# A change to a kernel

A Trainium2 kernel in raw Bass. Each change is traced through the code before it is run; then its result is given, and at the end why.

## The inputs

From the reference program:

~~~python
D_MODEL = 1024
BATCH = 1
SEQ = 1024
DEPTH = 2
DEC_BATCH = 8
DEC_SEQ = 8
PAST_LEN = 1024
PAGE_SIZE = 128
N_MIXERS = 2
N_A = (DEPTH + 1) // 2
N_B = DEPTH // 2
RW_HEAD = 64
RW_HEADS = D_MODEL // RW_HEAD
RW_DECAY_LORA = 64
RW_AAA_LORA = 64
RW_GATE_LORA = 160
RW_GN_EPS = 64e-5
ATT_GROUPS = ((128, 1), (512, 4), (2048, 16))
N_GROUPS = 3
ATT_HEADS = 8
ATT_HEAD_DIM = 64
ATT_WIDTH = ATT_HEADS * ATT_HEAD_DIM
ATT_SCALE = ATT_HEAD_DIM ** -0.5
ROT_DIM = ATT_HEAD_DIM // 4
ROPE_THETA = 500000.0
D_FF = 2816
CONV_W = 3
NORM_EPS = 1e-6
F32 = jnp.float32
kernel_name = 'hybrid_rwkv7_dilated_swa_convffn_step'
_drawn_inputs = setup_inputs
def setup_inputs(seed: int = 0) -> dict:
    key = jax.random.key(seed)
    ks = iter(jax.random.split(key, 64))
    nrm = lambda shape, scale=1.0: jax.random.normal(next(ks), shape, F32) * scale
    D = D_MODEL
    H, N = RW_HEADS, RW_HEAD
    F2 = 2 * D_FF
    wl = [min(w, PAST_LEN) for (w, _) in ATT_GROUPS]
    kvshape = lambda L: (N_B, DEC_BATCH, L, 2, ATT_HEADS, ATT_HEAD_DIM)
    return {
        'x_prompt': nrm((BATCH, SEQ, D)),
        'x_sample': nrm((DEC_BATCH, DEC_SEQ, D)),
        'state_shift': nrm((N_A, DEC_BATCH, D)),
        'state_wkv': nrm((N_A, DEC_BATCH, H, N, N), 0.3),
        'cache_kv_w128': nrm(kvshape(wl[0])),
        'cache_kv_w512': nrm(kvshape(wl[1])),
        'cache_kv_w2048': nrm(kvshape(wl[2])),
        'state_conv': nrm((DEPTH, DEC_BATCH, CONV_W - 1, F2)),
        'norm_g': 1.0 + nrm((DEPTH, 4, D), 0.05),
        'rw_mu': jax.random.uniform(next(ks), (N_A, 6, D), F32),
        'rw_wr': nrm((N_A, D, D), D ** -0.5),
        'rw_wk': nrm((N_A, D, D), D ** -0.5),
        'rw_wv': nrm((N_A, D, D), D ** -0.5),
        'rw_wo': nrm((N_A, D, D), D ** -0.5),
        'rw_w0': nrm((N_A, D), 0.5),
        'rw_w1': nrm((N_A, D, RW_DECAY_LORA), D ** -0.5),
        'rw_w2': nrm((N_A, RW_DECAY_LORA, D), 0.3 * RW_DECAY_LORA ** -0.5),
        'rw_a0': nrm((N_A, D), 0.5),
        'rw_a1': nrm((N_A, D, RW_AAA_LORA), D ** -0.5),
        'rw_a2': nrm((N_A, RW_AAA_LORA, D), 0.3 * RW_AAA_LORA ** -0.5),
        'rw_g1': nrm((N_A, D, RW_GATE_LORA), D ** -0.5),
        'rw_g2': nrm((N_A, RW_GATE_LORA, D), RW_GATE_LORA ** -0.5),
        'rw_kk': 0.85 + nrm((N_A, D), 0.05),
        'rw_ka': 1.0 + nrm((N_A, D), 0.05),
        'rw_rk': nrm((N_A, H, N), 0.1),
        'rw_lnx_g': 1.0 + nrm((N_A, D), 0.05),
        'rw_lnx_b': nrm((N_A, D), 0.02),
        'at_wqkv': nrm((N_B, D, 3 * N_GROUPS * ATT_WIDTH), D ** -0.5),
        'at_wo': nrm((N_B, ATT_WIDTH, D), ATT_WIDTH ** -0.5),
        'ff_wup': nrm((DEPTH, D, F2), D ** -0.5),
        'ff_conv_w': nrm((DEPTH, CONV_W, F2), CONV_W ** -0.5),
        'ff_conv_b': nrm((DEPTH, F2), 0.02),
        'ff_wdown': nrm((DEPTH, D_FF, D), D_FF ** -0.5),
    }
def setup_inputs(seed=0):
    import zlib
    import numpy as np
    out = dict(_drawn_inputs(seed))
    spreads = {}
    factors = {}
    for name, (base, spread) in spreads.items():
        noise = np.random.default_rng([zlib.crc32(name.encode()), seed]).standard_normal(out[name].shape)
        drawn = base * np.exp(spread * noise) if base else spread * noise
        out[name] = __import__('jax').numpy.asarray(drawn.astype(out[name].dtype))
    for name, factor in factors.items():
        out[name] = (out[name] * factor).astype(out[name].dtype)
    return out
~~~

## The kernel

This version passes the check below. Parts that the changes do not touch are left out, as marked.

~~~python
from contextlib import ExitStack
import numpy as np
import concourse.bass as bass
from concourse import mybir
F32 = mybir.dt.float32
ACT = mybir.ActivationFunctionType
ALU = mybir.AluOpType
AX = mybir.AxisListType
D, SEQ, NB, NS = 1024, 1024, 8, 8
P = 128
KT = D // P
T = SEQ + NB * NS
DFF = 2816
FT = DFF // P
PAIRS, HD, C = D // 128, 64, 64
# ... lines 16 to 22 left out
TB = [(0, 384), (384, 384), (768, 320)]
# ... lines 24 to 37 left out
        self.ps = ctx.enter_context(nc.psum_tensor("ps", [P, 8, 512], F32))
# ... lines 39 to 61 left out
def rmsnorm(m, gain, src):
# ... lines 63 to 66 left out
    with ExitStack() as ctx:
# ... lines 68 to 71 left out
        def _(act):
# ... lines 73 to 77 left out
            for b, (t0, n) in enumerate(TB):
                act.activation(rs[:, 0, t0:t0 + n], m.ps[:, b, 0:n], ACT.Sqrt,
                               bias=m.eps[:, 0:1], scale=1.0 / D).then_inc(rooted, 1)
        @block.tensor
        def _(pe):
            for k in range(KT):
                pe.wait_ge(squared, KT * u + k + 1)
                for b, (t0, n) in enumerate(TB):
# ... lines 86 to 89 left out
        def _(dve):
            for b, (t0, n) in enumerate(TB):
# ... lines 92 to 98 left out
def tail(m, a, layer, src, kt, weights, mixed, reload=None):
    nc = m.nc
    PADW = SEQ + 2 + NB * (NS + 2)
    NBLK = len(TB)
# ... lines 103 to 109 left out
    at = {u: n + 1 for n, u in enumerate(ups)}
    with ExitStack() as ctx:
        sem = lambda n: ctx.enter_context(nc.semaphore(f"t{layer}_{n}"))
        wo_first, wo_rest = sem("wo_first"), sem("wo_rest")
        xin = sem("xin") if reload is not None else None
# ... lines 115 to 119 left out
        y_out = sem("y_out") if g_next is None else None
# ... lines 121 to 124 left out
        wot = m.big[:, KT * T:KT * T + KT * kt * P].rearrange("p (n k c) -> p n k c", n=KT, c=P)
# ... lines 126 to 134 left out
        BW = TB[0][1]
# ... lines 136 to 139 left out
        SQ, ACC, TMP = zip(buffers(m.big, 17 * T), buffers(m.tmp, 0))
        ROOT = [[m.small[:, 12 * p + 6 * n:12 * p + 6 * n + 3] for n in range(2)] for p in range(2)]
        RINV = [[m.small[:, 12 * p + 6 * n + 3:12 * p + 6 * n + 6] for n in range(2)] for p in range(2)]
        norms = [2, 2 if g_next is not None else 1]
        subs = lambda b: [(j * P, min(P, TB[b][1] - j * P)) for j in range((TB[b][1] + P - 1) // P)]
# ... lines 145 to 150 left out
        def _(sp):
            sp.dma_start(wot[:, 0], weights[0]).then_inc(wo_first, 16)
            sp.dma_start(wot[:, 1:KT], weights[1:KT].rearrange("n p k c -> p n k c")).then_inc(wo_rest, 16)
            if reload is not None:
# ... lines 155 to 159 left out
            for f in range(FT):
                s = f % 2
                for q in range(2):
                    if f >= 2:
                        sp.wait_ge(up, at[f - 2, q, 2])
# ... lines 165 to 169 left out
            sp.wait_ge(up, at[FT - 2, 1, 2])
            sp.dma_start(wdt[0][:, 0:16, :], a["wdown"][layer, 0, :, 0:16, :]).then_inc(wd_head, 16)
            keep_rows(FT - 2)
            sp.wait_ge(up, at[FT - 1, 0, 2])
            sp.dma_start(wdt[0][:, 16:FT, :], a["wdown"][layer, 0, :, 16:FT, :]).then_inc(wd_last, 16)
            keep_rows(FT - 1)
            sp.wait_ge(up, at[FT - 1, 1, 2])
# ... lines 177 to 181 left out
            if g_next is None:
                for b, (t0, n) in enumerate(TB):
# ... lines 184 to 189 left out
        def _(pe):
# ... lines 191 to 204 left out
            def mixer(b, k):
                u = KT * b + k
                t0, n = TB[b]
# ... lines 208 to 211 left out
                for c in range(kt):
                    mm = pe.matmul(m.ps[:, u % 6, 0:n], wot[:, k, c, :], src[:, c, t0:t0 + n], start=(c == 0), stop=(c == kt - 1))
# ... lines 214 to 225 left out
            def expand(f, q, b):
                t0, n = TB[b]
                pe.wait_ge(wup[f % 2][q], 16 * (f // 2 + 1))
                if f:
                    pe.wait_ge(padded, at[f - 1, q, b])
                elif b < 2:
# ... lines 232 to 248 left out
            for b, (t0, n) in enumerate(TB):
                for k in range(KT):
# ... lines 251 to 254 left out
                    elif u % 2:
# ... lines 256 to 281 left out
        def _(act):
            def square(p, n, b, k, x):
                w = TB[b][1]
                if k == 0:
# ... lines 286 to 289 left out
                    dst = ACC[p][n][:, b % 2 if n == 0 else 0, 0:w]
                else:
# ... lines 292 to 294 left out
                    dst = SQ[p][n][:, slot(n, b, k), 0:w]
                return act.activation(dst, x, ACT.Square)
            def root(p, n, b):
                act.wait_ge(stat, count(p, n, b))
                act.activation(ROOT[p][n], m.ps[:, 6, 0:3], ACT.Sqrt, bias=m.eps[:, 0:1], scale=1.0 / D).then_inc(rooted, 1)
            def take(p, b, k):
                u = KT * b + k
                t0, n = TB[b]
                act.wait_ge(product, NU * p + u + 1)
                out = mixed if p == 0 else m.H
                act.activation(out[:, k, t0:t0 + n], m.ps[:, u % 6, 0:n], ACT.Copy)
                square(p, 0, b, k, m.ps[:, u % 6, 0:n]).then_inc(taken, 1)
            def squares(p, b):
                t0, n = TB[b]
# ... lines 309 to 323 left out
            for s in range(4):
                act.activation(hp[:, s, 0:2], m.ident[:, 0:2], ACT.Copy, scale=0.0)
            for n, (f, q, b) in enumerate(ups):
# ... lines 327 to 330 left out
                t0, w = TB[b]
                row = hp[:, 2 * (f % 2) + q, :]
                if b == 0:
# ... lines 334 to 336 left out
                    act.activation(pview(row)[:, :, 0:2],
                                   vec[:, f % 2, 8 + 16 * q:24 + 16 * q].rearrange("p (b s) -> p b s", b=NB), ACT.Copy)
                act.wait_ge(up, at[f, q, b])
                ps = m.ps[:, 3 * q + b, 0:w]
                if b < 2:
                    act.activation(row[:, 2 + t0:2 + t0 + w], ps, ACT.Copy).then_inc(padded, 1)
                else:
                    act.activation(row[:, 2 + t0:2 + SEQ], ps[:, 0:SEQ - t0], ACT.Copy)
                    act.activation(pview(row)[:, :, 2:2 + NS], ps[:, SEQ - t0:w].rearrange("p (b s) -> p b s", b=NB),
                                   ACT.Copy).then_inc(padded, 1)
# ... lines 347 to 356 left out
        def _(dve):
            def add_up(p, n, b, k):
                w = TB[b][1]
# ... lines 360 to 366 left out
            def residual(p, b, x, gain):
                t0, w = TB[b]
# ... lines 369 to 380 left out
            def normed(p, b, gain):
                t0, w = TB[b]
# ... lines 383 to 412 left out
            for f in range(FT):
                s = f % 2
                gate = hid[:, f, :]
# ... lines 416 to 418 left out
                for q, dst in enumerate((gate, cval)):
                    row = hp[:, 2 * s + q, :]
                    dve.wait_ge(padded, at[f, q, 2])
# ... lines 422 to 426 left out
                    parts = ((dst[:, 0:SEQ], lambda j: row[:, j:j + SEQ]), (sview(dst), lambda j: pview(row)[:, :, j:j + NS]))
# ... lines 428 to 436 left out
                dve.tensor_tensor(gate, gate, cval, ALU.mult).then_inc(hidden, 1)
# ... lines 438 to 440 left out
        def _(pool):
            for p in range(2):
                for b, (t0, w) in enumerate(TB):
                    if (p, b) == (0, 0) and reload is not None:
# ... lines 445 to 452 left out
def rwkv_inputs(m, a, scratch):
# ... lines 454 to 456 left out
    NU = 3 * PAIRS
    with ExitStack() as ctx:
# ... lines 459 to 465 left out
        lora = tiles(m.big, 16 * T, 3, T)
# ... lines 467 to 470 left out
        prev = tiles(m.tmp, KT * L1 + 48, KT, NB)
# ... lines 472 to 474 left out
        def _(sp):
            sp.dma_start(mu, a["mu"]).then_inc(params, 16)
            sp.dma_start(prev, a["shiftT"]).then_inc(params, 16)
# ... lines 478 to 500 left out
        def _(dve):
# ... lines 502 to 504 left out
            for k in range(KT):
# ... lines 506 to 508 left out
                ins = dve.tensor_tensor(xs[:, :, 0], prev[:, k, :], hs[:, :, 0], ALU.subtract)
# ... lines 510 to 518 left out
        def _(pe):
            u = 0
            for j, cols in enumerate(((0, 64), (64, 128), (128, 256), (256, 288))):
# ... lines 522 to 525 left out
                for b, (t0, n) in enumerate(TB):
# ... lines 527 to 535 left out
            for j in range(3):
                with pe.Fori(0, PAIRS // 2) as i:
                    for s in range(2):
                        pe.wait_ge(wload[s], i * 16 + (16 + 64 * j))
                        pe.wait_ge(mixed, 32 + 8 * j)
                        for b, (t0, n) in enumerate(TB):
# ... lines 542 to 548 left out
        def _(act):
            for j, (tile, lo, rows, func) in enumerate(((0, 0, 64, ACT.Tanh), (0, 64, 64, ACT.Copy),
                                                        (1, 0, 128, ACT.Sigmoid), (2, 0, 32, ACT.Sigmoid))):
                for b, (t0, n) in enumerate(TB):
                    act.wait_ge(product, 3 * j + b + 1)
                    act.activation(lora[lo:lo + rows, tile, t0:t0 + n], m.ps[lo:lo + rows, 3 * (j % 2) + b, 0:n],
                                   func).then_inc(copied, 1)
            with act.Fori(0, NU // 2) as i:
                for s in range(2):
                    for b, (t0, n) in enumerate(TB):
                        act.wait_ge(product, i * 6 + (12 + 3 * s + b + 1))
                        act.activation(stage[:, s, t0:t0 + n], m.ps[:, 3 * s + b, 0:n], ACT.Copy).then_inc(copied, 1)
def rwkv_core(m, a, scratch):
    nc = m.nc
    G3 = [(0, 6), (6, 12), (12, NCH)]
# ... lines 564 to 570 stand in the diff
                                                  (i, "x2"), (i, "y2")]
# ... lines 572 to 592 stand in the diff
    def numbered(first, before, after, end):
        order = list(first)
        for i in range(PAIRS):
            order += [(i - 1, n) for n in before if i] + [(i, n) for n in after[0]]
# ... lines 597 to 601 left out
    with ExitStack() as ctx:
        sem = lambda n: ctx.enter_context(nc.semaphore(f"rw_{n}"))
        ld_r = [sem(f"load_r{n}") for n in range(2)]
        consts, zeroed, ld_k, ld_v, ld_w, ld_g, ld_s, out_s = (
            sem(n) for n in ("consts", "zeroed", "load_k", "load_v", "load_lora", "load_gate", "load_state",
                             "state_out"))
        full, outd, outa, yfull, ytaken, am = (
# ... lines 609 to 615 left out
        V, G, Kk, SG, A, LS, EP, EI, B, K = (row(m.big, n) for n in (0, 1, 2, 3, 4, 5, 6, 7, 8, 9))
        YT, SQ = row(m.big, 10), row(m.big, 11)
# ... lines 618 to 622 left out
        lora = tiles(m.big, 16 * T, 3, T)
# ... lines 624 to 637 left out
        lw = small(2 * P).rearrange("p (n j) -> p n j", n=2)
        lg = small(2 * P).rearrange("p (n j) -> p n j", n=2)
        pv = small(8 * PAIRS).rearrange("p (i n) -> p i n", i=PAIRS)
# ... lines 641 to 646 left out
        PW0, PA0, PKK, PKA, PRK, PLG, PLB = range(7)
        col = lambda i, j: pv[:, i, j:j + 1]
        bc = lambda ap, n: ap.unsqueeze(1).broadcast_to([ap.shape[0], n, ap.shape[1]])
        halves = ((0, 64), (64, 128))
        heads = (slice(0, 64), slice(64, 128))
        EVENTS = ("q0", "diff", "rkr", "inv", "ready")
        def prepared(i, event):
            return 5 * i + EVENTS.index(event) + 1
        def bank(i, st, g, c0=0, c1=None):
            n = G3[g][1] - G3[g][0] if c1 is None else c1
# ... lines 657 to 662 stand in the diff
            who, before = TAKEN[i, st]
            eng.wait_ge({"d": outd, "a": outa, "y": ytaken}[who], before + g + 1)
        block = ctx.enter_context(nc.Block())
        @block.sync
        def _(sp):
            def fetch(dst, n, signal):
                sp.dma_start(dst, scratch[n]).then_inc(signal, 16)
            sp.dma_start(lw, a["lw2"][0, :, 0:2, :]).then_inc(ld_w, 16)
            sp.dma_start(pv, a["pv"].rearrange("i p n -> p i n")).then_inc(consts, 16)
            fetch(Kk, PAIRS, ld_k)
            for t, n in ((reset, "c_reset"), (ms, "c_masks"), (two, "c_two"), (bones, "c_bones"),
                         (mean64, "c_mean64"), (rowb, "c_rowb")):
                sp.dma_start(t, a[n]).then_inc(consts, 16)
            for lo, hi in halves:
                sp.dma_start(lm[lo:hi], a["c_level"][lo:hi, :, lo:hi]).then_inc(consts, 16)
            fetch(Rt[0], 0, ld_r[0])
# ... lines 679 to 685 stand in the diff
                    sp.wait_ge(prep_d, prepared(i, "ready"))
                    fetch(Kk, PAIRS + i + 1, ld_k)
                    if i:
# ... lines 689 to 695 stand in the diff
                sp.dma_start(lg, a["lw2"][i, :, 2:4, :]).then_inc(ld_g, 16)
                if i:
                    sp.wait_ge(std, (i - 1) * 17 + 17)
                    sp.dma_start(a["o_state"][i - 1], sout).then_inc(out_s, 16)
                    sp.dma_start(sbc, a["s0c"][i]).then_inc(ld_s, 16)
                if i < LAST:
                    wait_full(sp, i, "vt", 2)
                    fetch(V, 2 * PAIRS + i + 1, ld_v)
            sp.wait_ge(std, LAST * 17 + 17)
            sp.dma_start(a["o_state"][LAST], sout).then_inc(out_s, 16)
            sp.wait_ge(out_s, 16 * PAIRS)
        @block.gpsimd
        def _(pool):
            pool.memset(qm, 0.0).then_inc(zeroed, 1)
            pool.wait_ge(consts, 9 * 16)
            for i in range(PAIRS):
                for g, (c0, c1) in enumerate(G3):
                    wait_taken(pool, i, "at", g)
                    pool.tensor_tensor(AMc[:, c0:c1, :], ATc[:, c0:c1, :], bc(lm[:, 0, :], c1 - c0), ALU.mult).then_inc(am, 1)
                pool.wait_ge(acts, ACTS[i, "U"])
                pool.tensor_tensor(um, bc(Us, NB), rowb.unsqueeze(2).broadcast_to([P, NB, HD]), ALU.mult)
                pool.tensor_tensor(vm, bc(VTc[:, SC, :], NB), rowb.unsqueeze(2).broadcast_to([P, NB, HD]),
# ... lines 718 to 728 stand in the diff
            def roots(j):
                act.wait_ge(small_ps, SUMS[j, "keys"])
                act.activation(rootk, m.ps[:, 6, 0:18], ACT.Sqrt).then_inc(acts, 1)
            def powers(j):
                act.wait_ge(prep_d, prepared(j, "diff"))
                act.activation(EP, LS, ACT.Exp, scale=-DEC)
                act.activation(SG, SG, ACT.Exp, scale=-DEC)
            def inverse_powers(j):
                wait_full(act, j, "bonus", 2)
                act.activation(EI, LS, ACT.Exp, scale=DEC)
                act.drain()
                act.activation(pend[j % 2][:, 0:PC], EP[:, C - 1:SEQ:C], ACT.Copy)
                act.activation(pend[j % 2][:, PC:PC + NB], EP[:, SEQ + NS - 1:T:NS], ACT.Copy).then_inc(acts, 1)
            def out(i, st, dst, scale=1.0):
                for g, (c0, c1) in enumerate(G3):
                    wait_full(act, i, st, g)
                    act.activation(dst[:, c0:c1, :], bank(i, st, g), ACT.Copy, scale=scale).then_inc(outa, 1)
            def take_y(i, g):
                t0, n = TB[g]
                act.wait_ge(yfull, 3 * i + g + 1)
                act.activation(YT[:, t0:t0 + n], flat(i, "Y", g), ACT.Copy).then_inc(ytaken, 1)
            def deviations(i):
                wait_taken(act, i, "mean", 2)
                act.activation(SQ, YT, ACT.Square).then_inc(acts, 1)
            def deviation_roots(i):
# ... lines 754 to 772 stand in the diff
                if i:
                    deviations(i - 1)
                out(i, "bt", BTc)
                if i:
                    deviation_roots(i - 1)
                out(i, "kt", KTc)
                out(i, "vt", VTc)
                act.wait_ge(prep_d, prepared(i, "ready"))
                dst = qm.rearrange("p (b x) -> p b x", x=C + NS)[:, :, 0:NS]
                act.activation(dst, Qt[i % 2][:, SEQ:T].rearrange("p (b s) -> p b s", b=NB), ACT.Copy).then_inc(acts, 1)
                out(i, "qt", QTc)
                if ahead:
                    squares(ahead)
                out(i, "bv", BVc)
# ... lines 787 to 790 left out
                if ahead:
                    inverse_powers(ahead)
                out(i, "G", Gc, scale=-1.0)
                act.wait_ge(small_ps, SUMS[i, "U"])
# ... lines 795 to 810 stand in the diff
        @block.vector
        def _(dve):
            def normal_key(j):
# ... lines 814 to 825 stand in the diff
            def bonus_terms(j):
                dve.wait_ge(ld_r[j % 2], 16 * (j // 2 + 1))
                dve.drain()
                dve.scalar_tensor_tensor(out=EI, in0=Rt[j % 2], scalar=col(j, PRK), in1=Kk, op0=ALU.mult,
# ... lines 830 to 835 left out
            def unit_keys(j):
                for g, (t0, n) in enumerate(TB):
                    wait_full(dve, j, "kn", g)
                    dve.tensor_tensor(Qt[j % 2][:, t0:t0 + n], Qt[j % 2][:, t0:t0 + n], flat(j, "kn", g), ALU.mult).then_inc(outd, 1)
            def bonuses(j):
                dve.wait_ge(ld_v, 16 * (j + 1))
                for g, (t0, n) in enumerate(TB):
                    wait_full(dve, j, "bonus", g)
                    dve.tensor_tensor(BB[j % 2][:, t0:t0 + n], V[:, t0:t0 + n], flat(j, "bonus", g), ALU.mult).then_inc(outd, 1)
            def scale_a(j):
                wait_taken(dve, j, "kn", 2)
                dve.tensor_tensor(A, A, Qt[j % 2], ALU.mult)
# ... lines 848 to 850 left out
            def scale_q(j):
                dve.tensor_tensor(Qt[j % 2], Qt[j % 2], SG, ALU.mult)
            def scale_b(j):
                dve.drain()
                dve.tensor_tensor(B, A, EI, ALU.mult)
# ... lines 856 to 860 left out
            def mask(i, st, which, dst):
                for g, (c0, c1) in enumerate(G3):
                    wait_full(dve, i, st, g)
                    for s0, s1, sampled in split(g):
                        ins = dve.tensor_tensor(dst[:, s0:s1, :], bank(i, st, g, s0 - c0, s1 - c0),
                                                bc(ms[:, which + 2 * sampled, :], s1 - s0), ALU.mult)
                    ins.then_inc(outd, 1)
            def center(i):
                for g, (t0, n) in enumerate(TB):
                    wait_full(dve, i, "mean", g)
                    dve.tensor_tensor(YT[:, t0:t0 + n], YT[:, t0:t0 + n], flat(i, "mean", g), ALU.subtract).then_inc(outd, 1)
# ... lines 872 to 880 left out
            def finish(i):
                for g, (t0, n) in enumerate(TB):
                    wait_full(dve, i, "vn", g)
                    dve.scalar_tensor_tensor(out=YT[:, t0:t0 + n], in0=YT[:, t0:t0 + n], scalar=col(i, PLG), in1=flat(i, "vn", g),
                                             op0=ALU.mult, op1=ALU.mult).then_inc(outd, 1)
                dve.drain()
                dve.scalar_tensor_tensor(out=YT, in0=YT, scalar=col(i, PLB), in1=BB[i % 2], op0=ALU.add, op1=ALU.add)
                wait_taken(dve, i, "g", 2)
                dve.drain()
                dve.tensor_tensor(m.H[:, i, :], YT, G, ALU.mult).then_inc(done, 1)
# ... lines 891 to 894 left out
            def update(i, st, dst):
                for g, (c0, c1) in enumerate(G3):
                    wait_full(dve, i, st, g)
                    dve.tensor_tensor(dst[:, c0:c1, :], dst[:, c0:c1, :], bank(i, st, g), ALU.subtract).then_inc(outd, 1)
# ... lines 899 to 913 left out
            for i in range(PAIRS):
                ahead = i + 1 if i < LAST else None
                mask(i, "at", 0, ATc)
# ... lines 917 to 936 left out
                    dve.tensor_tensor(Xc[:, c0:c1, :], bc(two, c1 - c0), bank(i, "t0", g), ALU.subtract).then_inc(outd, 1)
# ... lines 938 to 991 left out
                for c in range(1, PC):
                    dve.wait_ge(stp, i * 16 + c)
                    dst = Sc[:, c, :] if c < PC - 1 else sout[:, 8, :]
                    dve.scalar_tensor_tensor(out=dst, in0=m.ps[:, 6 + c % 2, 0:HD], scalar=pend[i % 2][:, c:c + 1],
                                             in1=Nc[:, c, :], op0=ALU.mult, op1=ALU.add).then_inc(std, 1)
            center(LAST)
            sample_state(LAST)
            inverse_deviations(LAST)
            finish(LAST)
        @block.tensor
# ... lines 1002 to 1022 stand in the diff
                    mm = pe.matmul(m.ps[:, bank_, 2 * j:2 * j + 2], src[:, t0:t0 + P], bones[:, 0:P:64], start=True, stop=True)
                mm.then_inc(small_ps, 1)
            def spread(i, st, inv):
                for g in range(3):
                    free(i, st, g)
                    for j in range(3 * g, 3 * g + 3):
                        rows = slice(0, P) if j < 8 else slice(64, P)
                        for h, r in enumerate(heads):
                            mm = pe.matmul(m.ps[r, 3 * SLOT[i, st] + g, (j - 3 * g) * P:(j - 3 * g) * P + (P if j < 8 else 64)],
                                           inv[rows, 2 * j + h:2 * j + h + 1].broadcast_to([P if j < 8 else 64, 64]),
                                           m.ident[rows, rows], start=True, stop=True)
                    mm.then_inc(full, 1)
# ... lines 1035 to 1039 left out
            def key_norms(j):
                pe.wait_ge(prep_d, prepared(j, "inv"))
                spread(j, "kn", invk)
            def bonus(j):
                pe.wait_ge(prep_d, prepared(j, "rkr"))
                for g in range(3):
                    project(j, "bonus", g, [(bones, EI)])
            def means(i):
                for g in range(3):
                    wait_taken(pe, i, "Y", g)
                    project(i, "mean", g, [(mean64, YT)])
# ... lines 1051 to 1056 left out
            def chunks(i, st, parts, before=None, last=NCH):
                for g, (c0, c1) in enumerate(G3):
                    free(i, st, g)
                    if before is not None:
                        before(g)
                    for c in range(c0, min(c1, last)):
                        for q, (lhs, rhs) in enumerate(parts):
                            for r in heads:
                                mm = pe.matmul(m.ps[r, 3 * SLOT[i, st] + g, (c - c0) * C:(c - c0 + 1) * C], lhs[r, c, :],
                                               rhs[r, c, :] if len(rhs.shape) == 3 else rhs[r],
                                               start=(q == 0), stop=(q == len(parts) - 1))
                    mm.then_inc(full, 1)
            def y_part(i, c, lhs, rhs, start, stop, width=(0, C)):
                g = [g for g, (c0, c1) in enumerate(G3) if c0 <= c < c1][0]
                for r in heads:
                    o = (c - G3[g][0]) * C
                    mm = pe.matmul(m.ps[r, 3 * SLOT[i, "Y"] + g, o + width[0]:o + width[1]], lhs[r], rhs[r],
                                   start=start, stop=stop, skip_group_check=True)
                return mm
            pe.wait_ge(consts, 9 * 16)
            for l in range(6):
                for r in heads:
# ... lines 1079 to 1094 stand in the diff
                pe.wait_ge(prep_d, prepared(i, "ready"))
                chunks(i, "at", [(Bc, Qch)])
                chunks(i, "kq", [(Kc, Qch)])
                if i:
# ... lines 1099 to 1101 left out
                chunks(i, "bt", [(Bc, two)])
                if i:
                    var_sums(i - 1)
                chunks(i, "kt", [(Kc, two)])
                chunks(i, "vt", [(Vc, two)])
                if i:
                    var_norms(i - 1)
                chunks(i, "qt", [(Qch, two)])
                chunks(i, "bv", [(KQc, VTc)], lambda g: (wait_taken(pe, i, "vt", g), wait_taken(pe, i, "kq", g)))
# ... lines 1111 to 1113 left out
                for l in range(1, 6):
                    if l == 3 and ahead:
                        key_norms(ahead)
                    if l == 4 and ahead:
                        bonus(ahead)
# ... lines 1119 to 1131 left out
                for b in range(NB):
                    for r in heads:
                        mm = pe.matmul(m.ps[r, 6, 0:C], qm[r, b * C:(b + 1) * C], sbc[r, b, :], start=(b == 0), stop=(b == NB - 1))
                mm.then_inc(small_ps, 1)
                chunks(i, "G", [(Yc, BVc)], lambda g: (wait_taken(pe, i, "bv", g), wait_taken(pe, i, "y5", g)))
                chunks(i, "H", [(Yc, QTc)])
                pe.wait_ge(sampw, i + 1)
                for r in heads:
# ... lines 1140 to 1142 left out
                chunks(i, "N", [(BTc, Gc), (KTc, VTc)], lambda g: wait_taken(pe, i, "G", g))
                chunks(i, "RP", [(Hc, RBc)], None, PC)
                for g, (c0, c1) in enumerate(G3):
                    free(i, "Y", g)
# ... lines 1147 to 1155 left out
                for c in range(1, PC):
                    pe.wait_ge(std, i * 17 + c)
                    for r in heads:
                        mm = pe.matmul(m.ps[r, 6 + c % 2, 0:HD], Ec[r, c, :], Sc[r, c - 1, :], start=True, stop=True)
                    mm.then_inc(stp, 1)
                    if c == 1:
                        wait_taken(pe, i, "RP", 2)
# ... lines 1163 to 1174 stand in the diff
                    for r in heads:
                        mm = pe.matmul(m.ps[r, 6, :], lhs[r, SC, :], rhs[r].rearrange("p b v -> p (b v)"), start=(q == 0), stop=(q == 1))
                mm.then_inc(stp, 1)
            means(LAST)
# ... lines 1179 to 1181 left out
def prompt_attention(m, a, scratch):
    nc = m.nc
    with ExitStack() as ctx:
# ... lines 1185 to 1191 left out
        bt = lambda n, c=1: m.big[:, n * T:(n + c) * T]
        Q, K, V, R = bt(0), bt(1), bt(2), bt(3)
        NMZ = [tiles(m.big, (4 + 3 * g) * T, 3, T) for g in range(3)]
        AO = tiles(m.big, AO_TILE * T, AP_, T)
        Vt = m.big[:, 17 * T:17 * T + 8 * P].rearrange("p (n j) -> p n j", n=8)
        COS, SIN = bt(18), bt(19)
# ... lines 1198 to 1242 left out
        def _(pe):
            pe.sem_inc(proj, 45)
            pe.wait_ge(consts, 64)
            with pe.Fori(0, AP_) as i:
                for g in range(3):
                    def product(s, base, dest):
                        pe.wait_ge(wl[3 * g + s], i * 16 + 16)
                        for b, (t0, n) in enumerate(TB):
# ... lines 1251 to 1256 left out
                    def rotate(n_, src, base):
                        for b, (t0, n) in enumerate(TB):
# ... lines 1259 to 1272 left out
                    for i8 in range(8):
                        for rows, lhs in stationary(V, g, i8):
                            dst = m.ps[rows, 6 + i8 // 4, (i8 % 4) * P:(i8 % 4 + 1) * P]
                            if g < 2:
                                mm = pe.transpose(dst, lhs, m.ident[:, :])
                            else:
                                mm = pe.matmul(dst, lhs, m.ident[:, :], start=True, stop=True)
# ... lines 1280 to 1283 left out
                    def scores(n):
                        if n >= 2:
                            pe.wait_ge(biased, i * 24 + 8 * g + n - 1)
                        for h in range(2):
                            r = slice(64 * h, 64 * h + 64)
                            for q, kt in ((0, before(g, n)), (1, n)):
                                if kt is None:
                                    continue
                                lhs = tok(Q[r], g, n) if g < 2 else R[r, n * P:(n + 1) * P]
                                mm = pe.matmul(m.ps[:, 2 * (n % 2) + h, q * P:(q + 1) * P], lhs, tok(K[r], g, kt),
                                               start=True, stop=True)
                        mm.then_inc(sfull, 1)
                    def turn(n):
# ... lines 1297 to 1299 left out
                        for h in range(2):
                            for q in range(2):
                                if q or before(g, n) is not None:
# ... lines 1303 to 1305 left out
                    def values(n):
# ... lines 1307 to 1311 left out
                        for h in range(2):
                            if b4 is not None:
                                pe.matmul(ps[64 * h:64 * h + 64, 0:P], Vt[:, b4, 64 * h:64 * h + 64], PT[n % 2][:, h, 0, :],
                                          start=True, stop=False)
                            pe.matmul(ps[64 * h:64 * h + 64, 0:P], Vt[:, n, 64 * h:64 * h + 64], PT[n % 2][:, h, 1, :],
                                      start=(b4 is None), stop=True)
# ... lines 1318 to 1330 left out
        def _(act):
            with act.Fori(0, AP_) as i:
                for g in range(3):
                    for s, (dst, base, at) in enumerate(((Q, 0, 3), (K, 3, 6), (V, 0, 15))):
                        for b, (t0, n) in enumerate(TB):
                            act.wait_ge(proj, i * 45 + (45 + 15 * g + at - 3 + b + 1))
                            act.activation(dst[:, t0:t0 + n], m.ps[:, base + b, 0:n], ACT.Copy).then_inc(pta, 1)
                    for q in range(2):
                        act.wait_ge(vfull, i * 6 + 2 * g + q + 1)
                        act.activation(Vt[:, 4 * q:4 * q + 4, :].rearrange("p n j -> p (n j)"), m.ps[:, 6 + q, :],
                                       ACT.Copy).then_inc(vtaken, 1)
                    def exps(n):
                        act.wait_ge(maxed, i * 24 + 8 * g + n + 1)
                        lo = 0 if before(g, n) is not None else P
                        for h in range(2):
                            ins = act.activation(SM[n % 2][:, h, lo:2 * P], SM[n % 2][:, h, lo:2 * P], ACT.Exp,
                                                 bias=nm[:, n, h:h + 1], accum_out=zz[:, n, h:h + 1])
                        ins.then_inc(expd, 1)
                    def take(n):
# ... lines 1350 to 1353 left out
                        lo = 0 if before(g, n) is not None else 1
                        act.activation(PT[n % 2][:, :, lo:2, :], ps[:, :, lo:2, :], ACT.Copy).then_inc(pt, 1)
# ... lines 1356 to 1365 left out
        def _(dve):
            dve.wait_ge(consts, 64)
            dve.nop().then_inc(merged, 1)
            with dve.Fori(0, AP_) as i:
                for g in range(3):
                    for n_, (t, base) in enumerate(((Q, 0), (K, 3))):
                        for b, (t0, n) in enumerate(TB):
# ... lines 1373 to 1383 left out
                    for n in range(10):
                        if n < 8:
                            b4 = before(g, n)
                            lo, k0 = (0, 0) if b4 is not None else (P, 1)
# ... lines 1388 to 1398 left out
                        if n >= 2:
                            dve.wait_ge(nfull, i * 24 + 8 * g + n - 1)
                            src = m.ps[:, 6 + n % 2, 0:3 * P].rearrange("p (c q) -> p c q", c=3)
                            dst = tok(NMZ[g], g, n - 2)
                            if g == 2:
                                src = src.rearrange("p c (r j) -> p c r j", r=2)
                            dve.tensor_copy(dst, src).then_inc(ntaken, 1)
# ... lines 1406 to 1429 left out
def sampled_attention(m, a, scratch):
# ... lines 1431 to 1433 left out
    with ExitStack() as ctx:
# ... lines 1435 to 1442 left out
        kt = [m.big[:, b * w9:(b + 1) * w9].rearrange("p (n k) -> p n k", n=4) for b in range(2)]
# ... lines 1444 to 1454 left out
        def _(sp):
            for n, t in enumerate((q12, k12, v12)):
                sp.dma_start(t.rearrange("p g c t -> p (g c) t"), scratch[n].rearrange("n p t -> p n t")).then_inc(qkv_in, 16)
            with sp.Fori(0, ROUNDS) as i:
                for b in range(2):
                    sp.wait_ge(sfull, i * 1 + 1)
                    sp.dma_start(kt[b], a["kT"][bass.ds(i * 2 + b, 1)].rearrange("a p n k -> p (a n) k")).then_inc(kin[b], 16)
# ... lines 1462 to 1470 left out
        def _(pe):
# ... lines 1472 to 1479 left out
            with pe.Fori(0, ROUNDS) as i:
                pe.wait_ge(qrow, i * 1 + 1)
                for b in range(2):
# ... lines 1483 to 1486 left out
                    jobs = [(0, 0, P, 0, lambda c: kt[b][:, c, 0:P])]
                    for g in range(3):
                        jobs.append((0, P + 64 * g, 64, g, lambda c, g=g: k12[:, g, c, :]))
                    jobs.append((1, 0, 512, 1, lambda c: kt[b][:, c, P:P + 512]))
                    jobs.append((2, 0, 512, 2, lambda c: kt[b][:, c, P + 512:P + 1024]))
# ... lines 1492 to 1515 left out
        def _(act):
            for g in range(3):
                act.wait_ge(vtfull, g + 1)
                act.activation(vs[0:64, g, :], m.ps[0:64, g, :], ACT.Copy).then_inc(vtaken, 1)
            with act.Fori(0, ROUNDS) as i:
                act.wait_ge(maxed, i * 1 + 1)
                act.activation(ss, ss, ACT.Exp, bias=nm, accum_out=zz).then_inc(expd, 1)
                for n, (lo, hi, bank) in enumerate(((0, 4, 3), (4, 8, 4))):
                    act.wait_ge(ptfull, i * 3 + n + 1)
                    act.activation(ptb[:, lo:hi, :].rearrange("p n r -> p (n r)"), m.ps[:, bank, :], ACT.Copy).then_inc(pt, 1)
                act.wait_ge(ptfull, i * 3 + 3)
                act.activation(ptb[:, 8, :], m.ps[:, 5, 0:P], ACT.Copy).then_inc(pt, 1)
                act.activation(ptb[0:64, 9:12, :].rearrange("p n r -> p (n r)"), m.ps[0:64, 5, P:4 * P], ACT.Copy).then_inc(pt, 1)
# ... lines 1529 to 1561 left out
def hybrid_step(nc, a):
    rkv = nc.dram_tensor("rkv_scratch", [3 * PAIRS, P, T], F32, kind="Internal").ap()
# ... lines 1564 to 1580 left out
def _constants():
# ... lines 1582 to 1605 left out
    for d in range(P):
        if e[d] < 8:
            rot[d + 8, d] = -1
        elif e[d] < 16:
# ... lines 1610 to 1621 left out
    sm = np.full((NB // 2, P, 1344), NEG, f)
# ... lines 1623 to 1639 left out
def _rwkv_arrays(inp):
# ... lines 1641 to 1648 left out
    lw2 = np.zeros((PAIRS, P, 4, P), np.float32)
    cut = lambda w: w.reshape(w.shape[0], PAIRS, P).transpose(1, 0, 2)
# ... lines 1651 to 1655 left out
    pv = np.zeros((PAIRS, P, 8), np.float32)
    for j, n in enumerate(("rw_w0", "rw_a0", "rw_kk", "rw_ka", "rw_rk", "rw_lnx_g", "rw_lnx_b")):
        pv[:, :, j] = g(n).reshape(PAIRS, P)
    r["pv"] = pv
    s0 = g("state_wkv").reshape(NB, PAIRS, 2, HD, HD).transpose(1, 2, 4, 0, 3)
    r["s0c"] = np.ascontiguousarray(s0).reshape(PAIRS, P, NB, HD)
    bd = np.zeros((PAIRS, 2, HD, NB, 2, HD), np.float32)
    for h in range(2):
        bd[:, h, :, :, h] = s0[:, h]
    r["s0bd"] = bd.reshape(PAIRS, P, NB, P)
# ... lines 1666 to 1683 left out
    cw, cb, st = (np.asarray(inp[n]) for n in ("ff_conv_w", "ff_conv_b", "state_conv"))
# ... lines 1685 to 1687 left out
    st = st.reshape(2, NB, 2, 2, FT, P)
# ... lines 1689 to 1691 left out
_OUTS = {"o_y": (P, KT, T), "o_shift": (P, KT, 1 + NB), "o_state": (PAIRS, P, 9, HD),
         "o_k": (3 * AP_, P, T), "o_v": (3 * AP_, P, T), "o_conv": (2, 2 * FT, P, 2 + 2 * NB)}
def kernel(**inputs):
# ... lines 1695 to 1707 left out
    st = o["o_state"].reshape(PAIRS, 2, HD, 9, HD).transpose(3, 0, 1, 4, 2).reshape(9, 2 * PAIRS, HD, HD)
# ... lines 1709 to 1716 left out
~~~

## The check

Each version is built for the chip and then run in the instruction-level simulator with its race detector on. The run must end, and the outputs must be finite and agree with the reference within bounds. A version can fail by a data race, a semaphore race, a deadlock, NaN or inf, wrong values, a read of memory that it has not written, or a refusal by the build. The simulator fills memory that was never written with NaN and refuses most reads of bytes that still belong to an earlier tile.

## Change 1, to the kernel above

~~~diff
--- before.py
+++ after.py
@@ -564,7 +564,7 @@
     PC = NCH - 1
     SC = NCH - 1
     LAST = PAIRS - 1
-    PIPE = [(0, "sig"), (0, "a"), (0, "kn"), (0, "bonus"), (1, "sig"), (1, "a")]
+    PIPE = [(0, "sa"), (0, "kn"), (0, "bonus"), (1, "sa")]
     for i in range(PAIRS):
         PIPE += [(i, "at"), (i, "kq")] + ([(i - 1, "mean")] if i else []) + [(i, "rb"), (i, "rk"), (i, "bt"), (i, "kt"), (i, "vt")]
         PIPE += ([(i - 1, "vn")] if i else []) + [(i, "qt"), (i, "bv"), (i, "t0"), (i, "t1"), (i, "x1"), (i, "y1"), (i, "t2"),
@@ -572,21 +572,21 @@
         PIPE += ([(i + 1, "kn")] if i < LAST else []) + [(i, "t3"), (i, "x3"), (i, "y3")]
         PIPE += ([(i + 1, "bonus")] if i < LAST else []) + [(i, "t4"), (i, "x4"), (i, "y4"), (i, "t5"), (i, "y5"), (i, "G"),
                                                             (i, "H"), (i, "E"), (i, "N"), (i, "RP"), (i, "Y")]
-        PIPE += ([(i + 2, "sig"), (i + 2, "a")] if i + 2 < PAIRS else []) + [(i, "g")]
+        PIPE += ([(i + 2, "sa")] if i + 2 < PAIRS else []) + [(i, "g")]
     PIPE += [(LAST, "mean"), (LAST, "vn")]
-    BY_ACT = {"sig", "a", "g", "bt", "kt", "vt", "qt", "bv", "G"}
+    BY_ACT = {"sa", "g", "bt", "kt", "vt", "qt", "bv", "G"}
     SLOT, BEFORE, FULL, TAKEN = {}, {}, {}, {}
     slot, last, counts = 1, {}, {"d": 0, "a": 0, "y": 0, "full": 0}
     for n, (i, st) in enumerate(PIPE):
         prev = PIPE[n - 1][1] if n else None
-        if not (n > 6 and (st == "a" or st == "g" and prev == "a" or st == "at")):
+        if not (st == "g" and prev == "sa" or st == "at"):
             slot = 1 - slot
         SLOT[i, st] = slot
         BEFORE[i, st] = last.get(slot)
         last[slot] = (i, st)
         who = "y" if st == "Y" else "a" if st in BY_ACT else "d"
         TAKEN[i, st] = (who, counts[who])
-        counts[who] += 3
+        counts[who] += 6 if st == "sa" else 3
         if st != "Y":
             FULL[i, st] = counts["full"]
             counts["full"] += 3
@@ -657,6 +657,8 @@
             return m.ps[:, 3 * SLOT[i, st] + g, c0 * C:n * C].rearrange("p (c s) -> p c s", s=C)
         def flat(i, st, g):
             return m.ps[:, 3 * SLOT[i, st] + g, 0:TB[g][1]]
+        def both(i, q):
+            return m.ps[:, 3 * SLOT[i, "sa"] + q % 3, 0:TB[q // 2][1]]
         def wait_full(eng, i, st, g):
             eng.wait_ge(full, FULL[i, st] + g + 1)
         def wait_taken(eng, i, st, g):
@@ -679,7 +681,7 @@
             fetch(V, 2 * PAIRS, ld_v)
             fetch(Rt[1], 1, ld_r[1])
             sp.dma_start(sbc, a["s0c"][0]).then_inc(ld_s, 16)
-            wait_full(sp, 0, "a", 2)
+            wait_full(sp, 0, "sa", 2)
             sp.dma_start(lw, a["lw2"][1, :, 0:2, :]).then_inc(ld_w, 16)
             for i in range(PAIRS):
                 if i < LAST:
@@ -689,7 +691,7 @@
                         sp.wait_ge(yfull, 3 * i)
                         fetch(Rt[(i + 1) % 2], i + 1, ld_r[(i + 1) % 2])
                 if i + 2 < PAIRS:
-                    wait_full(sp, i + 1, "a", 2)
+                    wait_full(sp, i + 1, "sa", 2)
                     sp.dma_start(lw, a["lw2"][i + 2, :, 0:2, :]).then_inc(ld_w, 16)
                 if i:
                     wait_full(sp, i - 1, "g", 2)
@@ -718,11 +720,15 @@
                                    ALU.mult).then_inc(masked, 1)
         @block.scalar
         def _(act):
-            def gate(i, st, dst, bias, g):
+            def gates(i):
+                for g, (t0, n) in enumerate(TB):
+                    wait_full(act, i, "sa", g)
+                    for q, (dst, bias) in enumerate(((SG, PW0), (A, PA0))):
+                        act.activation(dst[:, t0:t0 + n], both(i, 2 * g + q), ACT.Sigmoid, bias=col(i, bias)).then_inc(outa, 1)
+            def out_gate(i, g):
                 t0, n = TB[g]
-                wait_full(act, i, st, g)
-                func, extra = (ACT.Copy, {}) if bias is None else (ACT.Sigmoid, {"bias": col(i, bias)})
-                act.activation(dst[:, t0:t0 + n], flat(i, st, g), func, **extra).then_inc(outa, 1)
+                wait_full(act, i, "g", g)
+                act.activation(G[:, t0:t0 + n], flat(i, "g", g), ACT.Copy).then_inc(outa, 1)
             def squares(j):
                 act.wait_ge(prep_d, prepared(j, "q0"))
                 act.activation(EP, Qt[j % 2], ACT.Square).then_inc(acts, 1)
@@ -754,19 +760,13 @@
                 act.wait_ge(small_ps, SUMS[i, "vars"])
                 act.activation(rootv, m.ps[:, 7, 0:18], ACT.Sqrt, bias=m.eps[:, 1:2], scale=1.0 / HD).then_inc(acts, 1)
             act.wait_ge(consts, 9 * 16)
-            for g in range(3):
-                gate(0, "sig", SG, PW0, g)
-            for g in range(3):
-                gate(0, "a", A, PA0, g)
+            gates(0)
             squares(0)
             roots(0)
             powers(0)
             inverse_powers(0)
             act.wait_ge(prep_d, prepared(0, "ready"))
-            for g in range(3):
-                gate(1, "sig", SG, PW0, g)
-            for g in range(3):
-                gate(1, "a", A, PA0, g)
+            gates(1)
             act.wait_ge(zeroed, 1)
             for i in range(PAIRS):
                 ahead = i + 1 if i < LAST else None
@@ -795,16 +795,14 @@
                 act.activation(Us, m.ps[:, 7, 0:HD], ACT.Copy, scale=-1.0).then_inc(acts, 1)
                 if i + 2 < PAIRS:
                     act.wait_ge(prep_d, prepared(i + 1, "ready"))
-                    for g in range(3):
-                        gate(i + 2, "sig", SG, PW0, g)
-                    for g in range(3):
-                        gate(i + 2, "a", A, PA0, g)
+                    gates(i + 2)
                 if i:
                     act.wait_ge(done, i)
                 take_y(i, 0)
-                for g in range(3):
-                    gate(i, "g", G, None, g)
+                out_gate(i, 0)
+                out_gate(i, 1)
                 take_y(i, 1)
+                out_gate(i, 2)
                 take_y(i, 2)
             deviations(LAST)
             deviation_roots(LAST)
@@ -814,12 +812,12 @@
                 dve.wait_ge(ld_k, 16 * (j + 1))
                 dve.tensor_scalar(Qt[j % 2], Kk, col(j, PKK), None, ALU.mult).then_inc(prep_d, 1)
             def decays(j):
-                wait_taken(dve, j, "sig", 2)
+                wait_taken(dve, j, "sa", 4)
                 dve.tensor_tensor_scan(LS, reset, SG, 0.0, ALU.mult, ALU.add)
                 dve.drain()
                 dve.tensor_tensor(SG, LS, SG, ALU.subtract).then_inc(prep_d, 1)
             def keys(j):
-                wait_taken(dve, j, "a", 2)
+                wait_taken(dve, j, "sa", 5)
                 dve.tensor_scalar(EI, A, -1.0, col(j, PKA), ALU.add, ALU.mult)
                 dve.drain()
                 dve.scalar_tensor_tensor(out=Kk, in0=EI, scalar=1.0, in1=Kk, op0=ALU.add, op1=ALU.mult)
@@ -1002,21 +1000,33 @@
         def _(pe):
             def free(i, st, g):
                 if BEFORE[i, st] is not None:
-                    wait_taken(pe, *BEFORE[i, st], g)
+                    wait_taken(pe, *BEFORE[i, st], g + 3 if BEFORE[i, st][1] == "sa" else g)
             def project(i, st, g, parts):
                 t0, n = TB[g]
                 free(i, st, g)
                 for q, (lhs, rhs) in enumerate(parts):
                     mm = pe.matmul(flat(i, st, g), lhs, rhs[:, t0:t0 + n], start=(q == 0), stop=(q == len(parts) - 1))
                 mm.then_inc(full, 1)
-            def decay_gate(i, g):
+            def gates(i, g):
+                t0, n = TB[g]
                 pe.wait_ge(ld_w, 16 * (i + 1))
-                project(i, "sig", g, [(lw[0:64, 0, :], lora[0:64, 0, :])])
-            def key_gate(i, g):
-                project(i, "a", g, [(lw[64:128, 1, :], lora[64:128, 0, :])])
-            def out_gate(i, g):
-                pe.wait_ge(ld_g, 16 * (i + 1))
-                project(i, "g", g, [(lg[:, 0, :], lora[:, 1, :]), (lg[0:32, 1, :], lora[0:32, 2, :])])
+                for q in (2 * g, 2 * g + 1):
+                    if q >= 3:
+                        wait_taken(pe, i, "sa", q - 3)
+                    elif BEFORE[i, "sa"] is not None:
+                        wait_taken(pe, *BEFORE[i, "sa"], q)
+                for c in heads:
+                    for q, r in enumerate(heads):
+                        mm = pe.matmul(both(i, 2 * g + q)[c], lw[r, q, c], lora[r, 0, t0:t0 + n], start=True, stop=True)
+                mm.then_inc(full, 1)
+            def out_gate(i, g, part):
+                t0, n = TB[g]
+                if part == 0:
+                    pe.wait_ge(ld_g, 16 * (i + 1))
+                    free(i, "g", g)
+                    pe.matmul(flat(i, "g", g), lg[:, 0, :], lora[:, 1, t0:t0 + n], start=True, stop=False)
+                else:
+                    pe.matmul(flat(i, "g", g), lg[0:32, 1, :], lora[0:32, 2, t0:t0 + n], start=False, stop=True).then_inc(full, 1)
             def sums(src, bank_):
                 for j in range(9):
                     t0 = min(j * P, T - P)
@@ -1079,16 +1089,12 @@
                     mm = pe.matmul(m.ps[r, 7, l * C:(l + 1) * C], lm[r, l, :], two[r], start=True, stop=True)
             mm.then_inc(small_ps, 1)
             for g in range(3):
-                decay_gate(0, g)
-            for g in range(3):
-                key_gate(0, g)
+                gates(0, g)
             key_sums(0)
             key_norms(0)
             bonus(0)
             for g in range(3):
-                decay_gate(1, g)
-            for g in range(3):
-                key_gate(1, g)
+                gates(1, g)
             for i in range(PAIRS):
                 ahead = i + 1 if i < LAST else None
                 Qch, Rch = ch(Qt[i % 2]), ch(Rt[i % 2])
@@ -1163,12 +1169,10 @@
                     mm = y_part(i, c, Sc[:, c - 1, :], Rch[:, c, :], False, True)
                     if c in (5, 11, 15):
                         mm.then_inc(yfull, 1)
-                    if c <= 3 and i + 2 < PAIRS:
-                        decay_gate(i + 2, c - 1)
-                    if 4 <= c <= 6 and i + 2 < PAIRS:
-                        key_gate(i + 2, c - 4)
-                    if 7 <= c <= 9:
-                        out_gate(i, c - 7)
+                    if c in (1, 3, 5) and i + 2 < PAIRS:
+                        gates(i + 2, c // 2)
+                    if c in (7, 8, 9, 11, 12, 13):
+                        out_gate(i, (c - 7) // 2 if c < 10 else (c - 8) // 2, (0, 1, 0, None, 1, 0, 1)[c - 7])
                 pe.wait_ge(std, i * 17 + PC)
                 pe.wait_ge(masked, i + 1)
                 for q, (lhs, rhs) in enumerate(((BTc, um), (KTc, vm))):
~~~

### Trace

**Step 1. The hunks.**
- PIPE: "sig" and "a" become one stage "sa" in the prologue and in the loop. BY_ACT follows, the slot rule changes, and "sa" counts 6 takes but still 3 fulls.
- `both(i, q)`: bank `3*SLOT + q % 3`, width `TB[q // 2][1]`.
- sync: the two `lw` reload waits now name "sa", 2.
- scalar: `gates` does six sigmoids into SG and A; `out_gate` copies into G. The order of `take_y(i, 1)` and gate 1 changes.
- vector: `decays` waits for sa index 4, `keys` for index 5.
- tensor: `free` adds 3 behind an "sa". `gates` issues four 64-column matmuls. `out_gate` splits into two parts.
- prologue and c loop: new issue points c = 1, 3, 5 and 7, 8, 9, 11, 12, 13.

**Step 2. Slots.** `slot` starts at 1. (0,sa) flips to 0, (0,kn) to 1, (0,bonus) to 0, (1,sa) to 1, and (0,at) stays at 1. From at(0) to the next "sa" come kq, rb, rk, bt, kt, vt (6), qt to y2 (15), kn (16), three more (19), bonus (20), t4 to y5 (25), G to Y (31), sa (32). So Y is in slot 0, and sa(2), g(0) and at(1) are in slot 1. Pairs with mean and vn add two flips, so parity holds. For pairs 6 and 7 there is no "sa", so prev is "Y" and g flips to 1 itself. Could sa share banks with the open Y sums? No: Y has banks 0-2, sa and g have 3-5, and the state recurrence has 6 and 7.

**Step 3. Parts and banks.** q = 0..5 go to relative banks 0,1,2,0,1,2, with widths 384, 384, 384, 384, 320, 320. PE call g writes q = 2g and 2g+1: (0,1), (2,0), (1,2). ACT reads q in the same order and increments `outa` once each. `wait_taken(pe, i, "sa", q - 3)` before q = 3, 4, 5 needs before+1, +2, +3, exactly the take of the same bank. For q < 3 the previous holder's take q is awaited: RP in the loop, kn for (1,sa), none for (0,sa). The last holder of bank g is q = g+3, which matches `g + 3 if BEFORE[i, st][1] == "sa"`. That covers bonus(0), at(0) and g(i).

**Step 4. Counters.** ACT order is gates(0), gates(1), the pair's outs, gates(i+2), then three out gates. In PIPE, sa(i+2) stands just before g(i), and Y counts on "y". So `counts["a"]` of 6 then 3 matches. `full` rises once per gates call (3 per sa) and once per out gate at part 1. PE order 1, 3, 5 then 8, 11, 13 matches sa then g. Y increments `yfull` only.

**Step 5. Operands.** `lw[r, q, c]` with q=0 is rows 0:64 of plane 0, and with q=1 rows 64:128 of plane 1: the old `lw[0:64, 0, :]` and `lw[64:128, 1, :]` cut into column halves. `lora[r, 0, ...]` gives the tanh rows for q=0 and the copied rows for q=1. The output `both(...)[c]` is 64 partitions starting at 0 or 64, and row position comes from the inputs, column from the output. One off-diagonal position, rows 64:128 into output partitions 0:64, already occurs in `spread` at j=8. Widths stay below 512.

**Step 6. Do two row tiles meet in one bank?** The Trainium skill's PSUM page warns that different row tiles may not write one bank at once. In one call, bank (2g)%3 receives only row half 0, and (2g+1)%3 only row half 1. For g=1, bank 0 changes from row half 1's neighbour use to q=3, but only after ACT has read q=0, hence after those matmuls completed. For the same bank the two column halves cover disjoint quadrants, so the second `start=True` does not clear the first half. The final matmul carries `full`; the TensorE page says matmuls complete in program order.

**Step 7. Split output gate.** Table by c: 7 → (0, part 0), 8 → (0,1), 9 → (1,0), 11 → (8-based: 3//2 = 1, part 1), 12 → (2,0), 13 → (2,1). The None is at c=10, which is excluded. Each bank gets start then stop with no other write in it between: intervening products go to banks 0-2 and 6/7. The open group therefore keeps its bits. `ld_g` is awaited before part 0, and the next `lg` load waits for g index 2 full, after the last part 1.

**Step 8. Deadlock at c=3?** PE waits for sa take 0, which ACT performs only after `prepared(i + 1, "ready")`. The earlier version already waited at c=4 for the "sig" take behind that same line. DVE's printed c loop contains only `stp` waits and updates, so ready(i+1) could not come between c=3 and c=4; nothing new is demanded of it. At c=5 takes 1 and 2 depend on fulls from c=1 and c=3. At c=7 onward, takes 3, 4 and 5 depend on fulls from c=3 and c=5. No cycle arises.

**Step 9. Prologue.** gates(0,1) waits for take 0; ACT has passed `consts` and reads after the first full. gates(1,1) waits for ACT, which waits for ready(0); bonus(0) was issued before it, and PE previously had to meet ready(0) before "at" anyway. SP reloads `lw` after (0,sa) full 3, so all four products of every call have been read; `ld_w` reaches 32 for gates(1).

**Step 10. ACT reorder.** ACT takes Y0 (full at c=5), gate 0 (8), gate 1 (11), Y1 (11), gate 2 (13), Y2 (15). PE issues Y's c=11 increment before gate 1 part 1. PE waits on none of these takes within the loop. G and YT stay behind `act.wait_ge(done, i)`.

**Step 11. SG and A.** SG is written at indices 0, 2, 4 and A at 1, 3, 5. `decays` waits for 4, `keys` for 5, so every part is written. Overwriting SG and A for i+2 remains behind ready(i+1), the same point as both former gates; scale_b and its follow-up are partly left out, but that barrier is untouched.

**Step 12. Weighing.** The riskiest access is q=3 writing bank 0 of the slot while the same stage is being read; `wait_taken(pe, i, "sa", q - 3)` closes it, with `g + 3` for the next occupant. Left-out lines could name a bank or a removed stage directly, but no printed line names a removed stage. No fault is found, and the forecast is that the check passes.

Verdict before the run: it passes the check (chance of passing: 87 in 100).

### Result

The version passed the check. It also gave the right result on a Trainium2 chip.

## Why change 1 passed

A near version failed with a data race:

~~~text
PsumBankConflict: PSUM bank conflict (core 0): PE WRITE(ps) and the earlier Activation READ(ps) both use PSUM bank 3, partitions 0-31, and nothing orders them: the earlier instruction is Activation instruction #112 and engine PE is only synchronized with Activation instructions through #111.
Prior Instruction I-999 : ACT Activation out=[dt.float32@sb_big_set+4736:[[23936, 128], [1, 384]]] in=[dt.float32@ps_set+1536:[[4096, 128], [1, 384]], dt.float32@sb_tmp_set+2833:[[5216, 128], [1, 1]], 1, 0] func=ActivationFunctionType.Sigmoid  update:S[rw_act_out]++1
[cut]
~~~

From that version to this one:

~~~diff
--- before.py
+++ after.py
@@ -1001,5 +1001,5 @@
             def free(i, st, g):
                 if BEFORE[i, st] is not None:
-                    wait_taken(pe, *BEFORE[i, st], g)
+                    wait_taken(pe, *BEFORE[i, st], g + 3 if BEFORE[i, st][1] == "sa" else g)
             def project(i, st, g, parts):
                 t0, n = TB[g]
@@ -1024,8 +1024,5 @@
                 if part == 0:
                     pe.wait_ge(ld_g, 16 * (i + 1))
-                    if PIPE[PIPE.index((i, "g")) - 1][1] == "sa":
-                        wait_taken(pe, i + 2, "sa", 3 + g)
-                    else:
-                        free(i, "g", g)
+                    free(i, "g", g)
                     pe.matmul(flat(i, "g", g), lg[:, 0, :], lora[:, 1, t0:t0 + n], start=True, stop=False)
                 else:
~~~

The easiest place to break is the handover of a bank from "sa" to the next stage in its slot. An "sa" stage uses each of its three banks twice, since `both` selects `3*SLOT[i, "sa"] + q % 3`. The last read of relative bank g is therefore take g+3, and `free` waits for it with `g + 3 if BEFORE[i, st][1] == "sa" else g`.

In `free`, the near version waited only for take g. Its message names an Activation Sigmoid read of bank 3, written to offset 4736 = 4*1088 + 384. That is A at t0 = 384, so q = 3 in slot 1.

The PE write is likely `chunks(0, "at", ...)`, because (0,at) follows (1,sa) in slot 1; the message does not name the stage. Inside `gates(1, 2)`, q = 5 had already made PE wait for take 2 (`outa` ≥ 9). That fits "only synchronized with Activation instructions through #111", with take 3 being #112. The short wait asked for only 7, while the passing line asks for 10.

The rule that two engines may not use one bank and quadrant unordered comes from the message and from the Trainium skill's PSUM page. The passing version ran clean on a chip; the near version on a chip is not run.

The trace in hindsight. The forecast was right. Step 3 decided it: it matched the last holder of each bank, q = g+3, with the wait in `free`, and named at(0) among the covered stages.

Step 1 is false in "The order of take_y(i, 1) and gate 1 changes": gate 1 precedes `take_y(i, 1)` in both versions, and it is gate 2 that now follows it, as step 10 lists. Step 6 is false in "bank 0 changes from row half 1's neighbour use to q=3": bank 0 held q = 0, which is row half 0, and q = 3 is row half 1. Its conclusion stands, because take 0 is awaited between them.

The pass settles, for this kernel, the doubts about deadlock at c = 3 (step 8), the split output group (step 7) and the ACT reorder (step 10). Step 11 rested partly on left-out lines before "ready". Step 12 allowed that unseen lines might name a removed stage; the pass closes that.

To carry over. When merged stages make one stage pass through each PSUM bank twice, check that the next holder of the bank waits for the last read of it, not the first, and recompute the take index at every such handover.
